# A change to a kernel

A Trainium2 kernel in raw Bass. Each change is traced through the code before it is run; then its result is given, and at the end why.

## The inputs

From the reference program:

~~~python
D_MODEL = 1024
BATCH = 1
SEQ = 512
DEPTH = 1
N_MIXERS = 3
RMS_EPS = 1e-6
RW_HEAD = 64
RW_HEADS = D_MODEL // RW_HEAD
RW_DECAY_LORA = 64
RW_AAA_LORA = 64
RW_GATE_LORA = 128
RW_LNX_EPS = 64e-5
RW_N_MIX = 6
SC_WIDTH = 3
LRU_WIDTH = D_MODEL
LRU_HEADS = 4
LRU_BLOCK = LRU_WIDTH // LRU_HEADS
LRU_CONV = 4
LRU_C = 8.0
N_EXPERTS = 16
EXPERT_FF = 2 * D_MODEL
CAPACITY_FACTOR = 2
N_LAYERS_A = (DEPTH + N_MIXERS - 1) // N_MIXERS
N_LAYERS_B = (DEPTH + N_MIXERS - 2) // N_MIXERS
N_LAYERS_C = DEPTH // N_MIXERS
kernel_name = "hybrid_rwkv7_shortconv_rglru_ecmoe_encoder"
~~~

The reference program's inputs, by name, type and shape:

~~~text
x: float32 [1, 512, 1024]
norm_mix_g: float32 [1, 1024]
norm_ffn_g: float32 [1, 1024]
router_w: float32 [1, 1024, 16]
exp_w_gate: float32 [1, 16, 1024, 2048]
exp_w_up: float32 [1, 16, 1024, 2048]
exp_w_down: float32 [1, 16, 2048, 1024]
final_norm_g: float32 [1024]
rw_mu: float32 [1, 6, 1024]
rw_w_in: float32 [1, 3, 1024, 1024]
rw_w0: float32 [1, 2, 1024]
rw_w1: float32 [1, 2, 1024, 64]
rw_w2: float32 [1, 2, 64, 1024]
rw_a0: float32 [1, 2, 1024]
rw_a1: float32 [1, 2, 1024, 64]
rw_a2: float32 [1, 2, 64, 1024]
rw_g1: float32 [1, 1024, 128]
rw_g2: float32 [1, 128, 1024]
rw_k_k: float32 [1, 1024]
rw_k_a: float32 [1, 1024]
rw_r_k: float32 [1, 16, 64]
rw_lnx_g: float32 [1, 1024]
rw_lnx_b: float32 [1, 1024]
rw_w_out: float32 [1, 1024, 1024]
sc_w_in: float32 [0, 1024, 3072]
sc_conv_w: float32 [0, 3, 1024]
sc_w_out: float32 [0, 1024, 1024]
lru_w_in: float32 [0, 1024, 2048]
lru_conv_w: float32 [0, 4, 1024]
lru_conv_b: float32 [0, 1024]
lru_w_a: float32 [0, 2, 4, 256, 256]
lru_b_a: float32 [0, 2, 1024]
lru_w_x: float32 [0, 2, 4, 256, 256]
lru_b_x: float32 [0, 2, 1024]
lru_lambda: float32 [0, 2, 1024]
lru_w_out: float32 [0, 1024, 1024]
~~~

## The kernel

This version passes the check below. Parts that the changes do not touch are left out, as marked.

~~~python
from contextlib import ExitStack
import numpy as np
import concourse.bass as bass
from concourse import mybir
F32 = mybir.dt.float32
ALU = mybir.AluOpType
ACT = mybir.ActivationFunctionType
AX_X = mybir.AxisListType.X
P = 128
D = 1024
SEQ = 512
TILES = SEQ // P
DC = D // P
HEAD = 64
HEADS = D // HEAD
HALF = 512
LORA = 64
# ... lines 18 to 23 left out
BASE = 16
LEVELS = 2
GIVEN = 1
UNITS = 2 * TILES
SLOTS = 2 * DC
SQUARE = SLOTS * HEAD * (HEAD + 1)
R_, KK_, BZ_, KD_, SW_ = range(5)
C_ID, C_CUM, C_SCORE, C_LEVEL, C_EYE, C_TRI, C_ONES, C_HEAD, C_SEL, C_IOTA, C_END = np.cumsum(
# ... lines 32 to 49 left out
class Chain:
    def __init__(self, eng, sem):
        self.eng, self.sem, self.n = eng, sem, 0
    def link(self, ins):
        ins.then_inc(self.sem, 1)
        self.n += 1
        self.eng.wait_ge(self.sem, self.n)
def wait_alone(eng, sem, value, tick):
    eng.wait_ge(sem, value)
    eng.sem_inc(tick, 1)
# ... lines 60 to 92 left out
def build_trunk(nc, io, out):
    scr = {
# ... lines 95 to 101 left out
    with ExitStack() as ctx:
        keep = {
            "con": ctx.enter_context(nc.sbuf_tensor("con", [P, C_END], F32)),
            "vec": ctx.enter_context(nc.sbuf_tensor("vec", [P, V_END, DC], F32)),
            "gate_low": ctx.enter_context(nc.sbuf_tensor("gate_low", [P, SEQ], F32)),
            "bonus": ctx.enter_context(nc.sbuf_tensor("bonus", [P, TILES, HEADS], F32)),
            "lent": ctx.enter_context(nc.sbuf_tensor("lent_slot", [P, DC, D], F32)),
            "w_out_load": ctx.enter_context(nc.semaphore("w_out_load")),
            "decays_in": ctx.enter_context(nc.semaphore("decays_in")),
            "sp_tick": ctx.enter_context(nc.semaphore("sp_tick")),
            "g2": ctx.enter_context(nc.sbuf_tensor("g2", [P, D], F32)),
            "g2_load": ctx.enter_context(nc.semaphore("g2_load")),
            "head_stat": ctx.enter_context(nc.sbuf_tensor("head_stat", [P, 4, HEADS], F32)),
            **{name: ctx.enter_context(nc.semaphore(name)) for name in ("centred", "squared", "spread_ready", "head_root", "bonus_step", "bonus_done", "lnx_load")},
            "chain": Chain(nc.vector, ctx.enter_context(nc.semaphore("dve_chain"))),
        }
        with nc.sbuf_tensor("y", [P, TILES, D], F32) as y:
# ... lines 119 to 121 left out
            with ExitStack() as moe:
                for name, shape in (("res", [P, TILES, D]), ("slot", [P, TILES, EXPERTS]), ("aff", [P, TILES, EXPERTS])):
                    keep[name] = moe.enter_context(nc.sbuf_tensor(name, shape, F32))
                ring = [moe.enter_context(nc.sbuf_tensor(f"ring{k}", [P, DC, D], F32)) for k in range(RING - 1)]
                keep["ring"] = [*ring[:2], keep["lent"], ring[2]]
                keep["landed"] = [[moe.enter_context(nc.semaphore(f"weights_landed{k}_{half}")) for half in range(2)] for k in range(RING)]
                mix_output(nc, io, scr, keep)
                experts(nc, io, keep, out)
def mix_inputs(nc, io, scr, keep):
    con, vec = keep["con"], keep["vec"]
    ident = con[:, C_ID:C_ID + P]
    with ExitStack() as ctx:
        def sb(name, *shape):
            return ctx.enter_context(nc.sbuf_tensor(name, list(shape), F32))
        def sem(name):
            return ctx.enter_context(nc.semaphore(name))
# ... lines 138 to 148 left out
        sq, rn, kk = sb("sq", P, SEQ), sb("rn", P, SEQ), sb("kk", P, SEQ)
        aT, kd, bz = sb("aT", P, 2, SEQ), sb("kd", P, 2, SEQ), sb("bz", P, 2, SEQ)
# ... lines 151 to 167 left out
        wv_load, v_scaled, v_mixed, v_mm, v_ev, v_out = (sem(f"first_{n}") for n in ("wv_load", "v_scaled", "v_mixed", "v_mm", "v_ev", "v_out"))
# ... lines 169 to 187 left out
        def _(sp):
# ... lines 189 to 201 left out
            sp.dma_start(w_v, w_in[2][:, :, 0:HALF]).then_inc(wv_load, 16)
            sp.wait_ge(proj_mm, 2 * DC)
            sp.wait_ge(sw_out[0], 16 * TILES)
            sp.dma_start(keep["lent"][:, SW_, :], scr["sw"][0, 0]).then_inc(keep["decays_in"], 16)
            for t in range(2):
                sp.wait_ge(v_ev, t + 1)
                sp.dma_start(scr["v"][t][:, 0:HALF], tok[:, t, 0:HALF]).then_inc(v_out, 16)
# ... lines 209 to 211 left out
            sp.wait_ge(v_out, 32)
        @block.gpsimd
        def _(pool):
            pool.dma_start(con[:, C_ID:C_ID + P], io["consts"][:, C_ID:C_ID + P]).then_inc(ident_load, 16)
# ... lines 216 to 218 left out
            pool.dma_start(con[:, C_ID + P:C_END], io["consts"][:, C_ID + P:C_END]).then_inc(con_load, 16)
# ... lines 220 to 230 left out
            for c in range(DC):
                pool.wait_ge(sw_done, c + 1)
                pool.dma_start(scr["sw"][c // TILES, c % TILES], tok[:, c % 2, :]).then_inc(sw_out[c % 2], 16)
                def spill(name, z, src):
                    dst = scr[name] if z is None else scr[name][z]
                    pool.dma_start(dst[:, :, c, :].rearrange("t p s -> p t s"),
                                   src.rearrange("p (t s) -> p t s", s=P)).then_inc(chunk_out, 16)
# ... lines 238 to 251 left out
        def _(act):
# ... lines 253 to 259 left out
            for i, (dst, fn) in enumerate(((tw, ACT.Tanh), (xa, ACT.Copy))):
                act.wait_ge(low_mm, i + 1)
                for z in range(2):
                    rows = slice(LORA * z, LORA * z + LORA)
# ... lines 264 to 267 left out
            for c in range(DC):
# ... lines 269 to 273 left out
                act.activation(kT[:, :], ps[2][:, :], ACT.Copy).then_inc(kr_ev, 1)
                act.activation(sq[:, :], ps[2][:, :], ACT.Square, scale=vec[:, V_KK, c:c + 1]).then_inc(sq_ev, 1)
# ... lines 276 to 285 left out
                act.activation(rT[:, :], ps[3][:, :], ACT.Copy).then_inc(kr_ev, 1)
            for k in range(2):
                act.wait_ge(sw_out[k], 16 * TILES)
            for t in range(2):
                act.wait_ge(v_mm, t + 1)
                act.activation(tok[:, t, 0:HALF], ps[t][:, :], ACT.Copy).then_inc(v_ev, 1)
        @block.tensor
        def _(pe):
# ... lines 294 to 309 left out
            for c in range(DC):
# ... lines 311 to 321 left out
                for m in range(2):
# ... lines 323 to 331 left out
                    if m == 0:
# ... lines 333 to 341 left out
                        pe.matmul(ps[6][:, :], con[:, C_HEAD:C_HEAD + P], sq[:, :], start=True, stop=True).then_inc(norm_mm, 1)
# ... lines 343 to 352 left out
        def _(dve):
# ... lines 354 to 361 left out
            for t in range(TILES):
                dve.wait_ge(sq_done, t + 1)
                dve.tensor_scalar(stat[:, 2, t:t + 1], stat[:, 0, t:t + 1], 1.0 / D, EPS, ALU.mult, ALU.add).then_inc(norm_max, 1)
                dve.wait_ge(root_done, t + 1)
                chain.link(dve.reciprocal(stat[:, 1, t:t + 1], stat[:, 1, t:t + 1]))
# ... lines 367 to 377 left out
            for c in range(DC):
                dve.wait_ge(neighbours, c + 1)
                chain.link(dve.scalar_tensor_tensor(out=shift[:, c, :], in0=shift[:, c, :], scalar=0.5, in1=hT[:, c, 1:SEQ + 1],
# ... lines 381 to 388 left out
            for c in range(DC):
                for h in range(2):
# ... lines 391 to 393 left out
                    cols = slice(HALF * h, HALF * h + HALF)
# ... lines 395 to 398 left out
                chain.link(dve.reciprocal(rn[:, :], rn[:, :]))
                if c:
                    dve.wait_ge(chunk_out, 16 * 6 * c)
                dve.scalar_tensor_tensor(out=kk[:, :], in0=kT[:, :], scalar=vec[:, V_KK, c:c + 1], in1=rn[:, :],
                                         op0=ALU.mult, op1=ALU.mult).then_inc(kk_done, 1)
                dve.wait_ge(kk_done, c + 1)
                for z in range(2):
                    dve.wait_ge(a_ev, 2 * c + z + 1)
                    chain.link(dve.tensor_scalar(ts[:, :], aT[:, z, :], -1.0, vec[:, V_KA, c:c + 1], ALU.add, ALU.mult))
                    chain.link(dve.scalar_tensor_tensor(out=kd[:, z, :], in0=ts[:, :], scalar=1.0, in1=kT[:, :],
                                                        op0=ALU.add, op1=ALU.mult))
                    last = dve.tensor_tensor(bz[:, z, :], kk[:, :], aT[:, z, :], ALU.mult)
                last.then_inc(keys_done, 1)
                chain.link(dve.tensor_tensor(ts[:, :], kd[:, 0, :], kd[:, 1, :], ALU.add))
# ... lines 413 to 420 left out
def recurrence(nc, io, scr, keep):
    con, y = keep["con"], keep["y"]
    ident = con[:, C_ID:C_ID + P]
    with ExitStack() as ctx:
        def sb(name, *shape):
            return ctx.enter_context(nc.sbuf_tensor(name, list(shape), F32))
        def sem(name):
            return ctx.enter_context(nc.semaphore(name))
        lent = keep["lent"][:, :, :].rearrange("p k d -> p (k d)")
        IN = lent[:, 0:5 * D].rearrange("p (s d) -> p s d", d=D)
        grow = lent[:, 5 * D:6 * D].rearrange("p (c s) -> p c s", s=P)
        QR = [lent[:, 6 * D:8 * D].rearrange("p (c u s) -> p c u s", u=2, s=P), sb("QR1", P, DC, 2, P), sb("QR2", P, DC, 2, P)]
        decay = sb("decay", P, DC, P + 1)
        BK = [sb(f"BK{b}", P, DC, 2, P) for b in range(2)]
        SC = [sb(f"SC{k}", P, 2, DC, 2, P) for k in range(3)]
        TK = sb("TK", P, DC, 2, P)
        UV = [sb(f"UV{b}", P, 2, DC, 2, HEAD) for b in range(2)]
        XT = [sb(f"XT{b}", P, SLOTS, HEAD) for b in range(2)]
        X, W = sb("X", P, SLOTS, HEAD), sb("W", P, SLOTS, HEAD)
        RN = sb("RN", P, DC, HEAD)
        S = [[sb(f"S{b}{q}", P, DC, HEAD) for q in range(2)] for b in range(2)]
        carry = [sb(f"carry{b}", P, DC, HEAD) for b in range(2)]
        p_mid, p_end = ([sb(f"{name}{k}", P, DC) for k in range(4)] for name in ("p_mid", "p_end"))
        step_on = sb("step_on", P, DC)
        NB, XB, step_sum = sb("NB", P, BASE, BASE), sb("XB", P, 2, BASE, BASE), sb("step_sum", P, BASE, BASE)
        WITH, BEFORE = (slice(1, P + 1), slice(0, P)), (slice(0, P), slice(1, P + 1))
        pS = [ctx.enter_context(nc.psum_tensor(f"pS{i}", [P, HALF], F32)) for i in range(2)]
# ... lines 448 to 465 stand in the diff
        state_ready, y_mm, y_ev = sem("state_ready"), sem("y_mm"), sem("y_ev")
        STREAM_SUM, V_SUM, FILLS = 16 * 4, 16 * 4, 10
        V_PIECES = [(0, 1), (1, 1), (2, 1), (3, 1), (2, 0), (3, 0)]
        V_SECOND = 4
        LAST = UNITS - 1
        keep["squares"] = SC[0][:, 0, 0:DC // 2, :, :].rearrange("p c u s -> p (c u s)")
        keep["lnx_g"] = decay[:, :, :].rearrange("p c s -> p (c s)")[:, 0:D]
        keep["lnx_b"] = BK[0][:, 0:DC // 2, :, :].rearrange("p c u s -> p (c u s)")
        v_last = BK[0][:, DC // 2:DC, :, :].rearrange("p c u s -> p (c u s)")
        def tile(n):
            return (TILES - 1) - n // 2 if n % 2 else n // 2
        def half(n, q):
            return 1 - q if n % 2 else q
        def rows(e):
            return slice(HEAD * e, HEAD * e + HEAD)
        def steps_summed(n):
            return 2 * n + 2 if n < UNITS - 2 else UNITS + n - 1
        def square(name, a, e):
# ... lines 484 to 499 stand in the diff
                        sp.dma_start(UV[n % 2][rows(1 - e), e, :, u, :], src).then_inc(v_in[n % 2], 16)
            def blocks(n):
                sp.wait_ge(score_ev, 8 * (n + 1))
# ... lines 503 to 586 stand in the diff
                def link(ins):
                    nonlocal done
                    done += 1
                    ins.then_inc(base_step, 1)
# ... lines 591 to 597 stand in the diff
                    on, cols = (slice(r + 1, BASE), slice(0, r + 1)) if b else (slice(0, r), slice(r, BASE))
                    h, w = BASE - 1 - k, k + 1
                    link(pool.tensor_tensor(step_sum[:, 0:h, 0:w], NB[:, on, r:r + 1].to_broadcast([P, h, w]),
                                            XB[:, 0, r:r + 1, cols].to_broadcast([P, h, w]), ALU.mult))
                    into = XB[:, 0, on, cols]
# ... lines 603 to 622 stand in the diff
                    act.activation(grow[:, cs, :], two[:, :, WITH[b]], ACT.Exp, scale=DECAY)
                    act.activation(p_end[k][:, cs], two[:, :, last], ACT.Exp, scale=-DECAY)
                    act.activation(p_mid[k][:, cs], two[:, :, first], ACT.Exp, scale=DECAY).then_inc(exp_done, 1)
            def turned_keys(n):
                if n:
                    act.wait_ge(s_mm, steps_summed(n - 1))
                for k in range(4):
                    act.wait_ge(tk_mm, 4 * n + k + 1)
                    act.activation(TK[:, 2 * k:2 * k + 2, :, :].rearrange("p c u s -> p (c u s)"), pS[k % 2][:, :], ACT.Copy).then_inc(tk_ev, 1)
            def negated_r(n, q):
                act.wait_ge(r_mm, 2 * n + q + 1)
                act.activation(RN[:, :, :].rearrange("p c v -> p (c v)"), (pT[0], pI[0])[q][:, :], ACT.Copy, scale=-1.0).then_inc(r_ev, 1)
            def removed(n, q):
                act.wait_ge(u_mm, 2 * n + q + 1)
                act.activation(UV[n % 2][rows(0), 0, :, half(n, q), :], pT[1 - q][rows(0), :].rearrange("p (c v) -> p c v", v=HEAD),
                               ACT.Copy).then_inc(u_ev[0], 1)
# ... lines 639 to 664 stand in the diff
                pe.wait_ge(decays_in, 16 * (n + 1))
                at = C_CUM + (P + 1) * (n % 2)
# ... lines 667 to 685 stand in the diff
                    c, u = 2 * g + j // 2, j % 2
                    for e in range(2):
                        mm = pe.matmul(pS[e][:, P * j:P * j + P], BK[n % 2][rows(e), c, u, :], QR[n % 3][rows(e), c, u, :], start=True, stop=True)
                        if j == 3:
                            mm.then_inc(score_mm, 1)
            def turn_keys(n, parts):
# ... lines 692 to 699 stand in the diff
                        mm = pe.transpose(pS[k % 2][:, P * j:P * j + P], BK[n % 2][:, 2 * k + j // 2, j % 2, :], ident)
                    mm.then_inc(tk_mm, 1)
            def project_v(pieces):
                for i in pieces:
                    t, h = V_PIECES[i]
                    if i >= 2:
                        pe.wait_ge(v_ev, i - 1)
                    for k in range(DC):
                        mm = pe.matmul(pT[i % 2][:, :], y[:, :, :].rearrange("p t d -> p (t d)")[:, SEQ * k + P * t:SEQ * k + P * t + P],
                                       w_v[h][:, k, :], start=k == 0, stop=k == DC - 1)
                    mm.then_inc(v_mm, 1)
            def fill(n, bank, g, lhsT, rhs):
                for j in range(DC):
                    for e in range(2):
                        mm = pe.matmul(pI[bank][rows(e), HEAD * j:HEAD * j + HEAD], lhsT(e, DC * g + j), rhs(e, DC * g + j), start=True, stop=True)
                mm.then_inc(inv_mm, 1)
            def scored(n):
                return lambda e, slot: SC[n % 3][rows(e), e, slot // 2, slot % 2, 0:HEAD]
            def of(buffer):
                return lambda e, slot: buffer[rows(e), slot, :]
            def sum_r(n, q):
                u = half(n, q)
                for c in range(DC):
                    for e in range(2):
                        mm = pe.matmul((pT[0], pI[0])[q][rows(e), HEAD * c:HEAD * c + HEAD], SC[n % 3][rows(1 - e), e, c, u, 0:HEAD],
                                       UV[n % 2][rows(1 - e), e, c, u, :], start=c == 0, stop=False, skip_group_check=True)
                mm.then_inc(r_part, 1)
            def sum_r_state(n, q):
# ... lines 728 to 731 left out
                for c in range(DC):
                    for e in range(2):
                        mm = pe.matmul((pT[0], pI[0])[q][rows(e), HEAD * c:HEAD * c + HEAD], QR[n % 3][rows(e), c, u, 0:HEAD],
                                       S[n % 2][q][rows(e), c, :], start=False, stop=True, skip_group_check=True)
                mm.then_inc(r_mm, 1)
            def solve_u(n, q):
                u = half(n, q)
                pe.wait_ge(r_ev, 2 * n + q + 1)
                for c in range(DC):
                    for e in range(2):
                        if q == 0 and e == 0 and c % 4 == 0:
                            pe.wait_ge(inv_ev, FILLS * n + 9 + c // 4)
                        mm = pe.matmul(pT[1 - q][rows(e), HEAD * c:HEAD * c + HEAD], XT[n % 2][rows(e), 2 * c + u, :], RN[rows(e), c, :],
                                       start=True, stop=True)
                mm.then_inc(u_mm, 1)
            def sum_state(n, q):
                u = half(n, q)
                for c in range(DC):
                    for e in range(2):
                        mm = pe.matmul(pT[q][rows(e), HEAD * c:HEAD * c + HEAD], TK[:, c, u, rows(e)], UV[n % 2][:, e, c, u, :],
                                       start=True, stop=True)
                mm.then_inc(s_mm, 1)
            def sum_y_state(n, q):
                u = half(n, q)
                for c in range(DC):
                    for e in range(2):
                        pe.matmul(pI[2 + e][rows(u), HEAD * c:HEAD * c + HEAD], QR[n % 3][rows(e), c, u, HEAD:P], S[n % 2][q][rows(e), c, :],
                                  start=c == 0, stop=False, skip_group_check=True)
            def sum_y(n, e):
                for c in range(DC):
                    for u in range(2):
                        mm = pe.matmul(pI[2 + e][rows(u), HEAD * c:HEAD * c + HEAD], SC[n % 3][:, e, c, u, HEAD:P], UV[n % 2][:, e, c, u, :],
                                       start=False, stop=True, skip_group_check=True)
                mm.then_inc(y_mm, 1)
            cumulate(0, range(4))
            pe.wait_ge(wv_load[1], 16)
            project_v(range(2))
            for g in range(4):
                scores(0, g)
            project_v(range(2, V_SECOND))
            cumulate(1, range(4))
            pe.wait_ge(wv_load[0], 16)
            project_v((V_SECOND,))
# ... lines 775 to 806 stand in the diff
                    fill(n, 2 + g, g, scored(n), of(X))
                for g in range(2):
                    pe.wait_ge(inv_ev, FILLS * n + 7 + g)
                    fill(n, g, g, of(W), of(XT[n % 2]))
                if n:
                    pe.wait_ge(s_ev, steps_summed(n - 1))
                solve_u(n, 0)
                sum_r(n, 1)
                for e in range(2):
                    pe.wait_ge(u_ev[e], 2 * n + 1)
                pe.wait_ge(tk_ev, 4 * (n + 1))
                sum_state(n, 0)
                sum_y_state(n, 0)
                pe.wait_ge(s_ev, steps_summed(n - 1) + 1 if n else 1)
                sum_r_state(n, 1)
# ... lines 822 to 868 stand in the diff
                for e in range(2):
                    at = C_SCORE + P * (2 * (n % 2) + e)
                    dve.wait_ge(score_mm, 8 * n + 2 * g + e + 1)
                    dve.tensor_tensor(SC[n % 3][:, e, 2 * g:2 * g + 2, :, :].rearrange("p c u s -> p (c u) s"),
                                      pS[e][:, :].rearrange("p (k s) -> p k s", s=P),
                                      con[:, at:at + P].unsqueeze(1).to_broadcast([P, 4, P]), ALU.mult).then_inc(score_ev, 1)
            def cross(n, level, g, bank, count):
                at = C_LEVEL + HEAD * level
                dve.wait_ge(inv_mm, FILLS * n + count)
                dve.tensor_tensor(W[:, DC * g:DC * g + DC, :], pI[bank][:, :].rearrange("p (k s) -> p k s", s=HEAD),
                                  con[:, at:at + HEAD].unsqueeze(1).to_broadcast([P, DC, HEAD]), ALU.mult).then_inc(inv_ev, 1)
            def add_to(n, buffer, g, bank, count):
                into = buffer[:, DC * g:DC * g + DC, :].rearrange("p k s -> p (k s)")
                dve.wait_ge(inv_mm, FILLS * n + count)
                dve.tensor_tensor(into, into, pI[bank][:, :], ALU.add).then_inc(inv_ev, 1)
            def removed(n, q):
                dve.wait_ge(u_mm, 2 * n + q + 1)
                dve.tensor_copy(UV[n % 2][rows(1), 1, :, half(n, q), :], pT[1 - q][rows(1), :].rearrange("p (c v) -> p c v", v=HEAD))\
                   .then_inc(u_ev[1], 1)
            def add_state(n, q):
# ... lines 889 to 893 left out
                elif n >= 2:
                    dve.wait_ge(state_ready, n - 1)
                into = (carry[b] if q else S[b][1])[:, :, :].rearrange("p c v -> p (c v)")
                dve.tensor_tensor(into, S[b][q][:, :, :].rearrange("p c v -> p (c v)"), pT[q][:, :], ALU.add).then_inc(s_ev, 1)
            def add_y(n, e):
                dve.wait_ge(y_mm, 2 * n + e + 1)
                into = y[:, tile(n), :].rearrange("p (c e v) -> p c e v", e=2, v=HEAD)[:, :, e, :]
                src = pI[2 + e][:, :].rearrange("p (c v) -> p c v", v=HEAD)
                if n < TILES:
                    ins = dve.tensor_copy(into, src)
                else:
# ... lines 905 to 958 stand in the diff
                    chain.link(dve.tensor_tensor(step_on[:, :], p_end[n % 4][:, :], p_mid[(n + 2) % 4][:, :], ALU.mult))
                    dve.wait_ge(s_ev, 2 * n + 2)
                    dve.tensor_tensor(S[b][0][:, :, :], carry[b][:, :, :], step_on[:, :].unsqueeze(2).to_broadcast([P, DC, HEAD]),
                                      ALU.mult).then_inc(state_ready, 1)
WEIGHT_BLOCKS = 6
RING = 4
def weight_block(io, expert, m):
    half = slice(D * (m // 2), D * (m // 2) + D) if m < 4 else slice(D * (m - 4), D * (m - 4) + D)
# ... lines 967 to 970 left out
def down_rows(io, expert, j, half):
    rows = io["exp_w_down"][0, bass.ds(expert, 1), D * j:D * j + D, :]
    return rows.rearrange("a (s h p c) d -> p (a s) h (c d)", s=2, h=2, p=P)[:, :, half, :]
def load_half_block(sp, io, keep, expert, m, slot, half):
    ks = slice(DC // 2 * half, DC // 2 * half + DC // 2)
    if m < 4:
        src, dst = weight_block(io, expert, m)[:, ks, :], keep["ring"][slot][:, ks, :]
    else:
        src, dst = down_rows(io, expert, m - 4, half), keep["ring"][slot][:, ks, :].rearrange("p (s c) d -> p s (c d)", s=2)
    sp.dma_start(dst, src).then_inc(keep["landed"][slot][half], 16)
def mix_output(nc, io, scr, keep):
    con, y, res, bonus = keep["con"], keep["y"], keep["res"], keep["bonus"]
    ident = con[:, C_ID:C_ID + P]
    with ExitStack() as ctx:
        def sb(name, *shape):
            return ctx.enter_context(nc.sbuf_tensor(name, list(shape), F32))
        def sem(name):
            return ctx.enter_context(nc.semaphore(name))
        w_out = keep["ring"][2]
        lent = keep["ring"][3]
        rows = lent[:, 0:3, :]
        g2, v_in, unread = keep["g2"], lent[:, 4:6, :], lent[:, 7, :]
        keep["squares"], keep["lnx_g"], keep["lnx_b"] = lent[:, 6, :], rows[:, 0, :], rows[:, 1, :]
# ... lines 994 to 1002 left out
        ps = [ctx.enter_context(nc.psum_tensor(f"mo_ps{i}", [P, HALF], F32)) for i in range(8)]
# ... lines 1004 to 1013 left out
        def _(sp):
# ... lines 1015 to 1017 left out
            def load_v(t):
                if t >= 3:
                    sp.wait_ge(gated, 2 * (t - 1))
                sp.dma_start(v_in[:, t % 2, :], scr["v"][TILE_ORDER[t]]).then_inc(v_load[t % 2], 16)
            load_v(1)
            for name in ("lnx_g", "lnx_b"):
                sp.dma_start(keep[name], io[f"rw_{name}"][0].partition_broadcast(P)).then_inc(keep["lnx_load"], 16)
            sp.dma_start(rows[:, 2, :], io["norm_ffn_g"][0].partition_broadcast(P)).then_inc(x_load, 16)
            sp.dma_start(res[:, :, :], io["x"].rearrange("b (t p) d -> p (b t) d", p=P)).then_inc(x_load, 16)
            sp.dma_start(w_router[:, :, :], io["router_w"][0].rearrange("(c p) e -> p c e", p=P)).then_inc(router_load, 16)
            load_v(2)
            load_block(0)
            load_v(3)
# ... lines 1031 to 1041 left out
        def _(act):
            def first(t):
# ... lines 1044 to 1046 left out
                for g in range(2):
                    act.wait_ge(turn1, 2 * t + g + 1)
                    act.activation(turned_in[:, 4 * g:4 * g + 4, :].rearrange("p c s -> p (c s)"), ps[2 + g][:, :], ACT.Copy).then_inc(turn1_ev, 1)
            def second(t):
# ... lines 1051 to 1056 left out
                for g in range(2):
                    act.wait_ge(turn2, 2 * t + g + 1)
                    act.activation(h2T[:, 4 * g:4 * g + 4, :].rearrange("p c s -> p (c s)"), ps[2 + g][:, :], ACT.Copy).then_inc(turn2_ev, 1)
# ... lines 1060 to 1068 left out
        def _(pe):
            def gate(t):
                for h in range(2):
                    if t:
                        pe.wait_ge(gated, 2 * (t - 1) + h + 1)
                    pe.matmul(ps[h][:, :], keep["gate_low"][:, P * TILE_ORDER[t]:P * TILE_ORDER[t] + P], g2[:, HALF * h:HALF * h + HALF],
# ... lines 1075 to 1133 left out
        def _(dve):
# ... lines 1135 to 1144 left out
            def second(t):
# ... lines 1146 to 1153 left out
                dve.tensor_scalar(stat[:, 1, t:t + 1], stat[:, 0, t:t + 1], 1.0 / D, EPS, ALU.mult, ALU.add).then_inc(res_mean, 1)
# ... lines 1155 to 1185 left out
def experts(nc, io, keep, out):
    con, h2, res, ring, landed = keep["con"], keep["y"], keep["res"], keep["ring"], keep["landed"]
    ident = con[:, C_ID:C_ID + P]
    with ExitStack() as ctx:
        def sb(name, *shape):
            return ctx.enter_context(nc.sbuf_tensor(name, list(shape), F32))
        def sem(name):
            return ctx.enter_context(nc.semaphore(name))
# ... lines 1194 to 1327 left out
        def _(act):
            for given in (gath_ev, scat_ev, hid_ev, silu_done, down_ev):
                act.sem_inc(given, GIVEN)
            def body(i):
                for g in range(2):
                    act.wait_ge(gath_mm, 2 * i + g + 1 + GIVEN)
                    act.activation(xin[:, 4 * g:4 * g + 4].rearrange("p c e s -> p (c e s)"), pX[g][:, :], ACT.Copy).then_inc(gath_ev, 1)
                for e in range(2):
                    n = 2 * i + e
                    for j in range(2):
# ... lines 1338 to 1340 left out
                        if j == 0:
                            act.wait_ge(scat_turn, n + 1 + GIVEN)
                            act.activation(scatter[:, :], pX[0][:, :], ACT.Copy).then_inc(scat_ev, 1)
                    for j in range(2):
                        act.wait_ge(hid_turn, 2 * n + j + 1 + GIVEN)
                        act.activation(hidT[:, j].rearrange("p c s -> p (c s)"), pX[j][:, :], ACT.Copy).then_inc(hid_ev, 1)
                    act.wait_ge(down_mm, 4 * n + 4)
                    for h in range(2):
                        act.activation(yexp[:, HALF * h:HALF * h + HALF], pD[h][:, :], ACT.Copy).then_inc(down_ev, 1)
# ... lines 1350 to 1362 left out
        def _(dve):
# ... lines 1364 to 1391 left out
            for k, (ts, tiles) in enumerate(((EARLY, range(TILES - 1)), (slice(TILES - 1, TILES), (TILES - 1,)))):
                dve.wait_ge(norm_squared, tiles[-1] + 1)
                dve.tensor_scalar(norm_stat[:, 1, ts], norm_stat[:, 0, ts], 1.0 / D, EPS, ALU.mult, ALU.add).then_inc(norm_mean, 1)
# ... lines 1395 to 1402 left out
def kernel(**inputs):
# ... lines 1404 to 1407 left out
    def give(name, a):
        a = np.ascontiguousarray(a)
        arrays[f"in_{name}"] = a
        io[name] = nc.dram_tensor(f"in_{name}", a.shape, mybir.dt.from_np(a.dtype), kind="ExternalInput").ap()
    for name in _INS:
        give(name, inputs[name])
    rows = np.concatenate([np.asarray(inputs[n]).reshape(-1, D)
# ... lines 1415 to 1421 left out
~~~

## The check

Each version is built for the chip and then run in the instruction-level simulator with its race detector on. The run must end, and the outputs must be finite and agree with the reference within bounds. A version can fail by a data race, a semaphore race, a deadlock, NaN or inf, wrong values, a read of memory that it has not written, or a refusal by the build. The simulator fills memory that was never written with NaN and refuses most reads of bytes that still belong to an earlier tile. The race detector takes semaphore waits and drains, with what follows from them, as order. Queue order serves between TensorE's matmuls and transposes, except in the row-tile case below; on another engine it does not order a compute instruction's write after an earlier compute instruction's read, whatever the distance. It also counts as data races, when nothing orders them, two engines on one PSUM bank and 32-partition quadrant, reads included; two matmuls from different row tiles of one tiling mode into one bank and quadrant; and two Pool instructions in which different Q7 cores both read or both write the same 16 partitions, the cores being counted from each operand's start partition. A wait on an engine's compute instruction covers its earlier compute instructions. Most reads of SBUF or PSUM bytes last written under another tensor's name are refused, padding included.

## Change 1, to the kernel above

~~~diff
--- before.py
+++ after.py
@@ -448,18 +448,19 @@
         pI = [ctx.enter_context(nc.psum_tensor(f"pI{i}", [P, HALF], F32)) for i in range(4)]
         pT = [ctx.enter_context(nc.psum_tensor(f"pT{i}", [P, HALF], F32)) for i in range(2)]
         w_v = [SC[k][:, :, :, :, :].rearrange("p e c u s -> p (e c u s)").rearrange("p (c e) -> p c e", e=HALF) for k in (2, 1)]
-        v_stage = [UV[k][:, :, :, :, :].rearrange("p e c u v -> p (e c u v)")[:, 0:D] for k in range(2)]
+        tk_flat = TK[:, :, :, :].rearrange("p c u s -> p (c u s)")
+        v_stage = [tk_flat[:, 0:HALF], tk_flat[:, HALF:D], W[:, :, :].rearrange("p k s -> p (k s)"), tk_flat[:, D:2 * D]]
         decays_in, streams_in = keep["decays_in"], sem("streams_in")
         v_in = [sem(f"v_in{b}") for b in range(2)]
         wv_load = [sem(f"wv_load{h}") for h in range(2)]
         v_mm, v_ev = sem("v_mm"), sem("v_ev")
-        v_out = [sem(f"v_out{b}") for b in range(2)]
-        cleared, zeroed = sem("cleared"), sem("zeroed")
+        v_out = [sem(f"v_out{t}") for t in range(TILES)]
+        cleared, x_cleared, zeroed = sem("cleared"), sem("x_cleared"), sem("zeroed")
         cum_mm, exp_done = sem("cum_mm"), sem("exp_done")
-        prep_dve, prep_keys = sem("prep_dve"), sem("prep_keys")
+        prep_done = sem("prep_done")
         score_mm, score_ev, tk_mm, tk_ev = sem("score_mm"), sem("score_ev"), sem("tk_mm"), sem("tk_ev")
-        blocks_out, blocks_in, base_step, base_done, base_out, base_in = (
-            sem(n) for n in ("blocks_out", "blocks_in", "base_step", "base_done", "base_out", "base_in"))
+        blocks_out, blocks_in, base_step, base_done = (sem(n) for n in ("blocks_out", "blocks_in", "base_step", "base_done"))
+        base_out, base_in = ([sem(f"{name}{a}") for a in range(2)] for name in ("base_out", "base_in"))
         inv_mm, inv_ev = sem("inv_mm"), sem("inv_ev")
         r_part, r_mm, r_ev, u_mm, s_mm, s_ev = sem("r_part"), sem("r_mm"), sem("r_ev"), sem("u_mm"), sem("s_mm"), sem("s_ev")
         u_ev = [sem(f"u_ev{e}") for e in range(2)]
@@ -484,16 +485,30 @@
             return scr[name][a].rearrange("(e h w) -> e h w", e=2, h=SLOTS)[e][:, 0:HEAD * HEAD].rearrange("h (s t) -> s h t", t=HEAD)
         def diagonal(name, a):
             return scr[name][a].rearrange("(k w) -> k w", k=P)[:, 0:BASE * HEAD].rearrange("k (s t) -> k s t", t=HEAD)[:, :, 0:BASE]
+        def load_streams(eng, n):
+            t, b = tile(n), n % 2
+            for s, src in ((R_, scr["r"][t]), (KK_, scr["kk"][t]), (BZ_, scr["bz"][b, t]), (KD_, scr["kd"][b, t])):
+                eng.dma_start(IN[:, s, :], src.rearrange("p c s -> p (c s)")).then_inc(streams_in, 16)
+        def send_inverses(eng, n, a, dst):
+            if n:
+                eng.wait_ge(base_in[a], 32 * n)
+            eng.dma_start(diagonal("inverses", a), XB[:, a]).then_inc(base_out[a], 16)
+            eng.wait_ge(base_out[a], 16 * (n + 1))
+            if a == 0 and n >= 2:
+                eng.wait_ge(u_mm, 2 * (n - 1))
+            if a == 1 and n:
+                eng.wait_ge(inv_mm, FILLS * (n - 1) + 8)
+            for e in range(2):
+                eng.dma_start(dst[rows(e), :, :], square("inverses", a, e)).then_inc(base_in[a], 16)
         block = ctx.enter_context(nc.Block())
         @block.sync
         def _(sp):
             def load_decays(n):
+                sp.wait_ge(cum_mm, 4 * n)
                 sp.dma_start(IN[:, SW_, :], scr["sw"][n % 2, tile(n)]).then_inc(decays_in, 16)
-            def load_streams(n):
-                t, b = tile(n), n % 2
-                for s, src in ((R_, scr["r"][t]), (KK_, scr["kk"][t]), (BZ_, scr["bz"][b, t]), (KD_, scr["kd"][b, t])):
-                    sp.dma_start(IN[:, s, :], src.rearrange("p c s -> p (c s)")).then_inc(streams_in, 16)
             def load_v(n):
+                if n < TILES:
+                    sp.wait_ge(v_out[tile(n)], 16)
                 for u in range(2):
                     for e in range(2):
                         src = scr["v"][tile(n)][rows(u), :].rearrange("t (c e v) -> t e c v", e=2, v=HEAD)[:, e]
@@ -503,84 +518,60 @@
                 if n:
                     sp.wait_ge(blocks_in, 16 * n)
                 for e in range(2):
-                    sp.dma_start(square("blocks", 0, e),
-                                 SC[n % 3][rows(e), e, :, :, 0:HEAD].rearrange("s c u t -> s (c u) t")).then_inc(blocks_out, 16)
+                    sp.dma_start(square("blocks", 0, e), SC[n % 3][rows(e), e, :, :, 0:HEAD].rearrange("s c u t -> s (c u) t")).then_inc(blocks_out, 16)
                 sp.wait_ge(blocks_out, 32 * (n + 1))
                 if n:
                     sp.wait_ge(base_done, n)
                 sp.dma_start(NB[:, :, :], diagonal("blocks", 0)).then_inc(blocks_in, 16)
             def inverses(n):
                 sp.wait_ge(base_done, n + 1)
-                if n:
-                    sp.wait_ge(base_in, 64 * n)
-                for a in range(2):
-                    sp.dma_start(diagonal("inverses", a), XB[:, a]).then_inc(base_out, 16)
-                sp.wait_ge(base_out, 32 * (n + 1))
-                if n >= 2:
-                    sp.wait_ge(u_mm, 2 * (n - 1))
-                if n:
-                    sp.wait_ge(inv_mm, FILLS * (n - 1) + 8)
-                for a, dst in enumerate((XT[n % 2], X)):
-                    for e in range(2):
-                        sp.dma_start(dst[rows(e), :, :], square("inverses", a, e)).then_inc(base_in, 16)
+                send_inverses(sp, n, 0, XT[n % 2])
             def load_w_v(h):
                 sp.dma_start(w_v[h], io["rw_w_in"][0, 2].rearrange("(c p) e -> p c e", p=P)[:, :, HALF * h:HALF * h + HALF])\
                   .then_inc(wv_load[h], 16)
             load_w_v(1)
-            load_streams(0)
             load_w_v(0)
-            sp.wait_ge(cleared, 3)
+            sp.wait_ge(x_cleared, 1)
             for a in range(2):
                 for e in range(2):
                     sp.dma_start(square("inverses", a, e), X[rows(e), :, :]).then_inc(zeroed, 16)
-            sp.wait_ge(prep_dve, 1)
-            sp.wait_ge(prep_keys, 1)
             load_decays(1)
-            load_streams(1)
             for t in range(2):
                 sp.wait_ge(v_ev, t + 1)
-                sp.dma_start(scr["v"][t][:, HALF:D], v_stage[t][:, HALF:D]).then_inc(v_out[t], 16)
+                sp.dma_start(scr["v"][t][:, HALF:D], v_stage[t]).then_inc(v_out[t], 16)
             blocks(0)
+            load_v(0)
+            load_decays(2)
             sp.wait_ge(zeroed, 64)
             inverses(0)
-            sp.wait_ge(prep_dve, 2)
-            sp.wait_ge(prep_keys, 2)
-            load_decays(2)
-            load_streams(2)
-            for t in range(2, TILES):
-                sp.wait_ge(v_ev, V_SECOND + t - 1)
-                sp.dma_start(scr["v"][t], v_stage[t % 2]).then_inc(v_out[t % 2], 16)
+            sp.wait_ge(v_ev, V_SECOND + 1)
+            sp.dma_start(scr["v"][2], v_stage[2]).then_inc(v_out[2], 16)
             blocks(1)
-            for t in range(2):
-                sp.wait_ge(v_out[t], 16 * TILES // 2)
-            load_v(0)
+            sp.wait_ge(v_ev, V_SECOND + 2)
+            sp.dma_start(scr["v"][3], v_stage[3]).then_inc(v_out[3], 16)
             for n in range(LAST):
                 if n:
                     sp.wait_ge(y_mm, 2 * n)
                 load_v(n + 1)
+                if n + 3 < UNITS:
+                    load_decays(n + 3)
                 inverses(n + 1)
-                if n + 3 < UNITS:
-                    sp.wait_ge(prep_dve, n + 3)
-                    sp.wait_ge(prep_keys, n + 3)
-                    load_decays(n + 3)
-                    load_streams(n + 3)
                 if n + 2 < UNITS:
                     blocks(n + 2)
             sp.wait_ge(tk_mm, 4 * LAST)
             sp.dma_start(v_last, scr["v"][TILE_ORDER[0]]).then_inc(v_in[0], 16)
             sp.dma_start(keep["lnx_b"], io["rw_lnx_b"][0].partition_broadcast(P)).then_inc(keep["lnx_load"], 16)
-            sp.wait_ge(prep_dve, UNITS)
+            sp.wait_ge(prep_done, UNITS)
             sp.dma_start(keep["lnx_g"], io["rw_lnx_g"][0].partition_broadcast(P)).then_inc(keep["lnx_load"], 16)
             sp.dma_start(keep["g2"][:, :], io["rw_g2"][0]).then_inc(keep["g2_load"], 16)
-            sp.wait_ge(prep_keys, UNITS)
             sp.wait_ge(y_mm, 2 * LAST)
             sp.dma_start(keep["lent"][:, :, :], io["rw_w_out"][0].rearrange("(c p) e -> p c e", p=P)).then_inc(keep["w_out_load"], 16)
         @block.gpsimd
         def _(pool):
+            load_streams(pool, 0)
             zeros = Chain(pool, cleared)
             for b in range(2):
                 zeros.link(pool.memset(S[b][0][:, :, :], 0.0))
-            zeros.link(pool.memset(X[:, :, :], 0.0))
             def base(n):
                 b, links = n % 2, 2 * BASE - 1
                 done = links * n
@@ -591,7 +582,8 @@
                     pool.wait_ge(base_step, done)
                 pool.wait_ge(blocks_in, 16 * (n + 1))
                 if n:
-                    pool.wait_ge(base_out, 32 * n)
+                    for a in range(2):
+                        pool.wait_ge(base_out[a], 16 * n)
                 link(pool.tensor_copy(XB[:, 0].rearrange("p s t -> p (s t)"), con[:, C_EYE:C_EYE + BASE * BASE]))
                 for k in range(BASE - 1):
                     r = k if b else BASE - 1 - k
@@ -603,20 +595,29 @@
                     link(pool.tensor_tensor(into, into, step_sum[:, 0:h, 0:w], ALU.add))
                 pool.tensor_copy(XB[:, 1], XB[:, 0].rearrange("p s t -> p t s")).then_inc(base_done, 1)
                 pool.wait_ge(base_done, n + 1)
+            pool.wait_ge(prep_done, 1)
+            load_streams(pool, 1)
             for n in range(UNITS):
                 base(n)
+                if n == 0:
+                    pool.wait_ge(zeroed, 64)
+                send_inverses(pool, n, 1, X)
+                if n + 2 < UNITS:
+                    pool.wait_ge(prep_done, n + 2)
+                    load_streams(pool, n + 2)
             pool.wait_ge(v_in[0], V_SUM * TILES + 16)
             add_bonus(pool, keep, 0, v_last)
         @block.scalar
         def _(act):
+            def zero_x():
+                act.activation(X[:, :, :].rearrange("p k s -> p (k s)"), con[:, 0:D], ACT.Copy, scale=0.0).then_inc(x_cleared, 1)
             def decays(n):
                 b, k = n % 2, n % 4
                 first, last = (P, 0) if b else (0, P)
                 for u in range(4):
                     act.wait_ge(cum_mm, 4 * n + u + 1)
                     if u == 0 and n:
-                        act.wait_ge(prep_dve, n)
-                        act.wait_ge(prep_keys, n)
+                        act.wait_ge(prep_done, n)
                     two = pS[u % 2][:, 0:2 * (P + 1)].rearrange("p (c s) -> p c s", s=P + 1)
                     cs = slice(2 * u, 2 * u + 2)
                     act.activation(decay[:, cs, :], two, ACT.Exp, scale=-DECAY)
@@ -639,26 +640,27 @@
             def projected(pieces):
                 for k in pieces:
                     t, h = V_PIECES[k]
-                    if t >= 2:
-                        act.wait_ge(v_out[t % 2], 16)
                     act.wait_ge(v_mm, k + 1)
-                    act.activation(v_stage[t % 2][:, HALF * h:HALF * h + HALF], pT[k % 2][:, :], ACT.Copy).then_inc(v_ev, 1)
+                    at = HALF * h if t >= 2 else 0
+                    act.activation(v_stage[t][:, at:at + HALF], pT[k % 2][:, :], ACT.Copy).then_inc(v_ev, 1)
+            zero_x()
             decays(0)
             projected(range(4))
             decays(1)
             projected(range(4, 6))
-            turned_keys(0)
             for n in range(UNITS):
                 if n + 2 < UNITS:
                     decays(n + 2)
+                if n == 0:
+                    for t in (0, 1, 3):
+                        act.wait_ge(v_out[t], 16)
+                turned_keys(n)
                 negated_r(n, 0)
                 if n == LAST:
                     head_norm_roots(act, keep, 0)
                 removed(n, 0)
                 negated_r(n, 1)
                 removed(n, 1)
-                if n < LAST:
-                    turned_keys(n + 1)
         @block.tensor
         def _(pe):
             def cumulate(n, quarters):
@@ -667,19 +669,19 @@
                 for u in quarters:
                     if u >= 2:
                         pe.wait_ge(exp_done, 4 * n + u - 1)
-                    elif n == 1:
-                        pe.wait_ge(score_ev, 8)
                     elif n:
-                        pe.wait_ge(tk_ev, 4 * (n - 1) - 1 + u)
+                        pe.wait_ge(score_ev, 8 * n)
                     for c in range(2):
                         mm = pe.matmul(pS[u % 2][:, (P + 1) * c:(P + 1) * (c + 1)], IN[:, SW_, P * (2 * u + c):P * (2 * u + c + 1)],
                                        con[:, at:at + P + 1], start=True, stop=True)
                     mm.then_inc(cum_mm, 1)
             def scores(n, g):
                 if g == 0:
-                    pe.wait_ge(prep_dve, n + 1)
-                    pe.wait_ge(prep_keys, n + 1)
-                    pe.wait_ge(exp_done, 4 * (n + 1))
+                    pe.wait_ge(prep_done, n + 1)
+                    if n >= 2:
+                        pe.wait_ge(tk_ev, 4 * (n - 1))
+                    else:
+                        pe.wait_ge(exp_done, 4 * (n + 1))
                 else:
                     pe.wait_ge(score_ev, 8 * n + 2 * g)
                 for j in range(4):
@@ -692,8 +694,10 @@
                 for k in parts:
                     if k >= 2:
                         pe.wait_ge(tk_ev, 4 * n + k - 1)
+                    elif n + 2 < UNITS:
+                        pe.wait_ge(exp_done, 4 * (n + 2) + 3 + k)
                     elif n < LAST:
-                        pe.wait_ge(score_ev, 8 * (n + 2))
+                        pe.wait_ge(score_ev, 8 * UNITS)
                     else:
                         pe.wait_ge(tk_ev, 4 * n)
                     for j in range(4):
@@ -775,32 +779,32 @@
             for g in range(4):
                 scores(1, g)
             project_v((V_SECOND + 1,))
-            turn_keys(0, range(4))
-            pe.wait_ge(cleared, 3)
+            cumulate(2, (0, 1))
+            pe.wait_ge(cleared, 2)
             pe.wait_ge(v_ev, len(V_PIECES))
             for n in range(UNITS):
                 ahead = n + 2 < UNITS
-                pe.wait_ge(base_in, 64 * (n + 1))
+                for a in range(2):
+                    pe.wait_ge(base_in[a], 32 * (n + 1))
                 if n:
                     pe.wait_ge(inv_ev, FILLS * n)
                     pe.wait_ge(r_ev, 2 * n)
                 fill(n, 0, 0, scored(n), of(X))
                 if ahead:
-                    cumulate(n + 2, (0, 1))
+                    cumulate(n + 2, (2, 3))
                 fill(n, 1, 1, scored(n), of(X))
                 pe.wait_ge(v_in[n % 2], V_SUM * (n // 2 + 1))
                 if n:
                     for e in range(2):
                         pe.wait_ge(u_ev[e], 2 * n)
                 sum_r(n, 0)
-                if ahead:
-                    cumulate(n + 2, (2, 3))
                 for g in range(2):
                     pe.wait_ge(inv_ev, FILLS * n + 1 + g)
                     if n:
                         pe.wait_ge(y_ev, 2 * n - 1 + g)
                     fill(n, 2 + g, g, of(XT[n % 2]), of(W))
                     fill(n, g, g, of(W), of(XT[n % 2]))
+                    turn_keys(n, (2 * g, 2 * g + 1))
                 sum_r_state(n, 0)
                 for g in range(2):
                     pe.wait_ge(inv_ev, FILLS * n + 3 + 2 * g)
@@ -822,47 +826,43 @@
                 if ahead:
                     scores(n + 2, 0)
                 sum_y_state(n, 1)
+                if ahead:
+                    scores(n + 2, 1)
                 solve_u(n, 1)
                 if ahead:
-                    scores(n + 2, 1)
+                    scores(n + 2, 2)
                 for e in range(2):
                     pe.wait_ge(u_ev[e], 2 * n + 2)
                 if ahead:
                     sum_state(n, 1)
-                    scores(n + 2, 2)
+                    scores(n + 2, 3)
                 sum_y(n, 0)
-                if ahead:
-                    scores(n + 2, 3)
-                if n < LAST:
-                    turn_keys(n + 1, (0, 1))
+                if n + 3 < UNITS:
+                    cumulate(n + 3, (0, 1))
                 sum_y(n, 1)
-                if n < LAST:
-                    turn_keys(n + 1, (2, 3))
         @block.vector
         def _(dve):
             chain = keep["chain"]
             def removed_keys(n, e):
-                if e == 0:
-                    dve.wait_ge(exp_done, 4 * n + 4)
-                    dve.wait_ge(streams_in, STREAM_SUM * (n + 1))
-                    if n >= 2:
-                        dve.wait_ge(tk_mm, 4 * (n - 1))
+                if n >= 2 and e == 0:
+                    dve.wait_ge(tk_mm, 4 * (n - 1))
                 dve.tensor_tensor(BK[n % 2][rows(e), :, :, rows(e)], IN[rows(e), BZ_, :].rearrange("p (c u s) -> p c u s", u=2, s=HEAD),
                                   grow[rows(e), :, :].rearrange("p c (u s) -> p c u s", s=HEAD), ALU.mult)
             def added_keys(n, e):
                 ins = dve.tensor_tensor(BK[n % 2][rows(e), :, :, rows(1 - e)], IN[rows(e), KD_, :].rearrange("p (c u s) -> p c u s", u=2, s=HEAD),
                                         grow[rows(e), :, :].rearrange("p c (u s) -> p c u s", s=HEAD), ALU.mult)
                 if e:
-                    ins.then_inc(prep_keys, 1)
+                    ins.then_inc(prep_done, 1)
             def queries(n, k):
                 b = n % 2
-                if n >= 3:
-                    dve.wait_ge(y_mm, 2 * (n - 2))
+                if k == 0:
+                    dve.wait_ge(exp_done, 4 * n + 4)
+                    dve.wait_ge(streams_in, STREAM_SUM * (n + 1))
+                    if n >= 3:
+                        dve.wait_ge(y_mm, 2 * (n - 2))
                 stream, span = ((KK_, BEFORE[b]), (R_, WITH[b]))[k]
-                ins = dve.tensor_tensor(QR[n % 3][:, :, :, rows(k)], IN[:, stream, :].rearrange("p (c u s) -> p c u s", u=2, s=HEAD),
+                dve.tensor_tensor(QR[n % 3][:, :, :, rows(k)], IN[:, stream, :].rearrange("p (c u s) -> p c u s", u=2, s=HEAD),
                                          decay[:, :, span].rearrange("p c (u s) -> p c u s", s=HEAD), ALU.mult)
-                if k:
-                    ins.then_inc(prep_dve, 1)
             def masked(n, g):
                 if g == 0 and n >= 3:
                     dve.wait_ge(y_mm, 2 * (n - 2))
@@ -905,54 +905,55 @@
                     ins = dve.tensor_tensor(into, into, src, ALU.add)
                 ins.then_inc(y_ev, 1)
             def prep(n):
+                for k in range(2):
+                    queries(n, k)
                 for e in range(2):
                     removed_keys(n, e)
+                for e in range(2):
                     added_keys(n, e)
-                for k in range(2):
-                    queries(n, k)
             for n in range(2):
                 prep(n)
                 for g in range(4):
                     masked(n, g)
-            dve.wait_ge(cleared, 3)
+            dve.wait_ge(cleared, 2)
+            dve.wait_ge(v_out[2], 16)
             for n in range(UNITS):
                 ahead = n + 2 < UNITS
                 for g in range(2):
                     cross(n, 0, g, g, 1 + g)
                 if ahead:
-                    removed_keys(n + 2, 0)
+                    for k in range(2):
+                        queries(n + 2, k)
                 if n == LAST:
                     dve.wait_ge(y_ev, 2 * LAST)
                     head_norm(dve, keep, 0)
                 for g in range(2):
                     add_to(n, X, g, 2 + g, 3 + 2 * g)
                     add_to(n, XT[n % 2], g, g, 4 + 2 * g)
+                if ahead:
+                    removed_keys(n + 2, 0)
                 for g in range(2):
                     cross(n, 1, g, 2 + g, 7 + g)
-                if ahead:
-                    removed_keys(n + 2, 1)
                 for g in range(2):
                     add_to(n, XT[n % 2], g, g, 9 + g)
                 if n == LAST:
                     scale_and_add(dve, keep, 0, v_last)
                 if ahead:
-                    added_keys(n + 2, 0)
+                    removed_keys(n + 2, 1)
                 removed(n, 0)
                 if ahead:
-                    queries(n + 2, 0)
+                    added_keys(n + 2, 0)
                 add_state(n, 0)
                 if ahead:
                     added_keys(n + 2, 1)
-                    queries(n + 2, 1)
                     masked(n + 2, 0)
+                    masked(n + 2, 1)
                 removed(n, 1)
                 if ahead:
-                    masked(n + 2, 1)
+                    masked(n + 2, 2)
                     add_state(n, 1)
-                    masked(n + 2, 2)
+                    masked(n + 2, 3)
                 add_y(n, 0)
-                if ahead:
-                    masked(n + 2, 3)
                 add_y(n, 1)
                 if ahead:
                     b = n % 2
~~~

### Trace

1. The diff, in order.
 - Declarations: `v_stage` moves from UV to `TK` and `W`. `v_out` becomes four semaphores. `x_cleared` is new. `prep_dve` and `prep_keys` merge into `prep_done`. `base_out` and `base_in` split by `a`.
 - Helpers: `load_streams` and `send_inverses` take an engine.
 - SP: `load_decays` waits on `cum_mm`, `load_v` on `v_out[tile(n)]`; SP keeps only the `a=0` inverses.
 - Pool: loads streams, sends the `a=1` inverses into X, and loses the X memset.
 - ACT: `zero_x`; `turned_keys(n)` moves into unit n.
 - PE: `cumulate(n+3,(0,1))` at a unit's end, `turn_keys(n)` inside unit n, `scores` moved earlier, waits changed on pS.
 - DVE: `queries` first, key steps and `masked` reordered.

2. Staging. TK flat has 8·2·128 = 2048 columns: t=0 gets 0:512, t=1 gets 512:1024, t=3 gets 1024:2048. W has 16·64 = 1024 columns for t=2. Pieces (0,1) and (1,1) write 512 columns at 0; tiles 2 and 3 write at `HALF*h`. All fit and are disjoint. Tile 2 is whole at piece index 4, so `v_ev` 5; tile 3 at index 5, so `v_ev` 6. SP waits exactly those.

3. Who overwrites the stages? W is first rewritten by DVE `cross(0,...)`, after `dve.wait_ge(v_out[2], 16)`. TK is first rewritten by `turned_keys(0)`, after `for t in (0, 1, 3): act.wait_ge(v_out[t], 16)`. Each `v_out[t]` receives one DMA, so 16 means landed. `load_v(0..3)` uses tiles 0, 3, 1, 2 and waits for each one's DMA; units 4 to 7 reuse those tiles. UV has no staging user any more. Closed.

4. X. `zero_x` reads `con[:, 0:D]`; ID, CUM, SCORE and LEVEL alone take 128 + 258 + 512 + 128 = 1026 columns, so 1024 lie inside con, which the two loads in the first block fill. The values are the constants of identities and masks; times 0.0 they give zero. The destination is 16·64 = 1024 columns. SP waits `x_cleared` before sending the zeros; Pool waits `zeroed` 64 before its DMA overwrites X. Could a later X load meet a reader? PE reads X in fills 1, 2, 7 and 8 of a unit, and `inv_mm` `FILLS*(n-1)+8` covers them. Closed by that wait.

5. XT and XB. For n>=2 the XT load waits `u_mm` 2(n-1), both solves of unit n-2. XB is rewritten by `base(n)` only after both `base_out[a]` reach 16n. Each `a` has its own DRAM part, and its diagonal write waits `base_in[a]` 32n. PE waits both at 32(n+1). Every issuing engine waits `base_done` n+1 first, Pool inside `base`. Closed.

6. Streams and decays in IN. `load_streams(n+2)` waits `prep_done` n+2, the count of `added_keys(n+1,1)`. Queries and removed keys of that unit come earlier on DVE, and a wait on an engine's compute instruction covers its earlier compute instructions. `load_decays(n)` waits `cum_mm` 4n; only PE reads SW_, and 4n is all quarters of units 0 to n-1. `decays_in` is 16(n+1), counting the DMA from the first block. ACT rewrites `decay` and `grow` after `prep_done` n. `queries(n,0)` carries `exp_done` 4n+4 and `streams_in` 64(n+1) for the rest of prep. Closed.

7. pS, unit 0. `cumulate(2,(0,1))` waits `score_ev` 16, so `masked(1)` has finished reading. Quarters 2 and 3 wait `exp_done` 9 and 10. `turn_keys(0,(0,1))` waits 11 and 12, ACT's reads of quarters 2 and 3 from pS[0] and pS[1]. Keys 2 and 3 wait `tk_ev` 1 and 2. `scores(2,0)` waits `tk_ev` 4. `cumulate(3,(0,1))` waits `score_ev` 24.
 Middle unit 3: `exp_done` 23 and 24 for turns, `tk_ev` 16 before `scores(5,0)`, `score_ev` 48 before `cumulate(6)`.
 Units 6 and 7: turns wait `score_ev` 64, then `tk_ev` 28. Each bank changes hands only after its reader. The bank-sharing hazard in the Trainium skill's PSUM page is therefore met by waits.

8. BK, TK and QR. `removed_keys(n+2,0)` waits `tk_mm` 4(n+1), all four turns of unit n, and scores of unit n precede them on PE. TK for unit n waits `s_mm` `steps_summed(n-1)`: 2 at n=1, 13 at n=7, matching two sums per unit through unit 5 and one in unit 6. QR at n>=3 waits `y_mm` 2(n-2), which finishes unit n-3. SC keeps the same wait. w_v[1] is SC[1], whose last reader (3,1) precedes `scores(1)`; w_v[0] is SC[2], whose last reader precedes `scores(2)`. Closed.

9. Does startup deadlock? SP needs `cum_mm` 4, then `v_ev` 1 and 2, `score_ev` 8, `v_out[0]`, `cum_mm` 8, then `base_done` 1. None needs a later SP act. PE's `cumulate(2)` needs `load_decays(2)`, issued before `inverses(0)`. Pool's `base(0)` needs only `blocks(0)` and the constants. ACT's `turned_keys(0)` needs `v_out[3]`, sent after `blocks(1)`, which needs `score_ev` 16 and `base_done` 1. DVE emits those before its loop. No cycle.

10. Does a unit deadlock? SP trip n waits `cum_mm` 4(n+3); PE reaches that after `fill(n,0,0)`, needing `inverses(n)` from the previous trip. PE's second turn pair waits ACT, which is past `decays(n+2)` once quarters 2 and 3 are issued. DVE blocks at `removed_keys` only after its additions through `inv_mm` 10n+6, and PE's last turns follow fill 6.
 Tail of unit n: PE `scores` 0, 1, `solve_u(n,1)`, `scores` 2, `sum_state`, `scores` 3; DVE `masked` 0, 1, `removed`, `masked` 2, `add_state`, `masked` 3. `scores(g)` needs `masked(g-1)`, always earlier on DVE; `sum_state(n,1)` needs `removed(n,1)`, before `masked` 2. `cumulate(n+3,(0,1))` then needs `masked` 3, fed already. Pool in unit n+1 waits `inv_mm` 10n+8, which needs streams n+2 at most, loaded before `base(n+1)`. Closed.

11. The end. `load_decays` runs to unit 7 at n=4, and `cumulate(7,(0,1))` is in unit 4. `lnx_b` and `v_last` enter BK[0] after `tk_mm` 28, past unit 6's turns. `lnx_g` enters decay after `prep_done` 8. w_out enters lent after that and `y_mm` 14, past unit 6's use of QR[0]. `cleared` reaches 2 with two memsets, as PE and DVE now ask. SWDGE on Pool carries plain float copies, which the Trainium skill permits. The handover between blocks, with the scr spills, lies in left-out lines and rests on those.

12. Weighing. No fault is found. The riskiest new access is ACT writing staged v into TK before the turned keys overwrite it; the three `v_out` waits close it. Next is pS passing between cumulation, turns and scores, closed by `exp_done`, `tk_ev` and `score_ev`. The forecast is a pass, with residual doubt in left-out lines.

Verdict before the run: it passes the check (chance of passing: 83 in 100).

### Result

The version passed the check. It also gave the right result on a Trainium2 chip.

## Why change 1 passed

A near version failed with a data race:

~~~text
RaceCondition: Single-core race (core 0)
WRITE(W) without proper synchronization with prior op READ(W) that updates v_out2 to 16, but this WRITE only waited on v_out2 >= 0. The prior op is SDMA packets on HWDGE queue of SP (qSPDynamicHW) engines 0,1,2,3,4,5,6,7,8,9,10,11,12,13,14,15 (#41 on engine 0).
Prior Instruction I-1255 :  SP DMACopy wait:S[v_ev]>=5 out=[dt.float32@scratch_v_set+262144:[[1024, 128], [1, 1024]]] in=[dt.float32@W_set:[[1024, 128], [1, 1024]]] queue=qSPDynamicHW mode=Copy oob_is_err=True cce_op=AluOpType.bypass single_packet=False ant_dge_precooked=True  update:S[v_out2]+=16
[cut]
~~~

From that version to this one:

~~~diff
--- before.py
+++ after.py
@@ -917,4 +917,5 @@
                     masked(n, g)
             dve.wait_ge(cleared, 2)
+            dve.wait_ge(v_out[2], 16)
             for n in range(UNITS):
                 ahead = n + 2 < UNITS
~~~

The easiest place to break is `W`. It now holds staged v tile 2 (`v_stage[2]`), which SP sends with `sp.dma_start(scr["v"][2], v_stage[2]).then_inc(v_out[2], 16)`, and DVE's `cross(0, 0, ...)` then overwrites `W`.

Besides the `v_out[2]` wait, DVE's last waits before that write are `cleared` and `inv_mm`. The latter follows PE's `v_ev` and `base_in` waits, so it proves ACT filled `W`, not that the DMA has read it. SP issues that DMA after `inverses(0)`, so `base_in` cannot cover it.

`dve.wait_ge(v_out[2], 16)` supplies the missing order. The near version lacks exactly that line. Its message names the W READ by I-1255, waiting `S[v_ev]>=5` and updating `S[v_out2]+=16`, against a WRITE that "only waited on v_out2 >= 0". The writing instruction is cut off; it is likely `cross`.

The rule comes from the Trainium skill's DMA page and the message: a DMA's bytes are settled only when its completion semaphore has the full 16. The `TK` stages get the same treatment from ACT's waits on `v_out` for tiles 0, 1 and 3.

The trace in hindsight. The forecast was right. Step 3 decided it: it names `cross(0,...)` as the first rewriter of W and quotes the v_out[2] wait that the near version lacks.

Step 9 is false where, after "score_ev 16 and base_done 1", it writes "DVE emits those before its loop". DVE emits only `score_ev`; `base_done` comes from Pool's `base(0)`. The no-cycle finding stands, since `base(0)` needs only `blocks(0)` and constants.

Step 4's constant layout and finite values, and step 11's handover between blocks, rested on left-out lines. The pass settles both for the simulator, and the chip gave the right result. Step 12 ranked TK first; the run shows W is as exposed.

To carry over. When a change stages DMA data in a buffer that a compute engine later overwrites, check that the first overwriter is ordered after the outgoing DMA's completion, by its own wait on that DMA's completion count or by what follows from other waits and drains; a wait showing that the buffer was filled does not cover the DMA's read.
